# Merged expert and paged-attention phase: which value rows TensorE takes, where the sample search sits, and the order of accumulator reuse

A Trainium2 kernel in raw Bass, reviewed for correctness before it was run.

## The reference

~~~python
import math, functools
import jax, jax.numpy as jnp
from jax import lax
import numpy as np
D_MODEL = 1024
BATCH = 1
SEQ = 512
DEPTH = 1
DEC_BATCH = 8
DEC_SEQ = 1
PAST_LEN = 2048
PAGE_SIZE = 128
MLA_HEADS = 8
D_NOPE = 128
D_ROPE = 64
D_QK = D_NOPE + D_ROPE
D_V = 128
D_LATENT = 512
ROPE_THETA = 10000.0
Q_BLOCK = 128
D_INNER = 2 * D_MODEL
SSM_HEADDIM = 64
SSM_HEADS = D_INNER // SSM_HEADDIM
SSM_GROUPS = 4
D_STATE = 128
CONV_W = 4
CONV_DIM = D_INNER + 2 * SSM_GROUPS * D_STATE
SSD_CHUNK = 128
PEER_HEADS = 8
N_KEYS = 128
N_EXPERTS = N_KEYS * N_KEYS
D_KEY = 256
PEER_TOPK = 16
TOK_BLOCK = 128
N_ADA = 6
EPS = 1e-6
IN_SPLITS = (MLA_HEADS * D_QK, D_LATENT, D_ROPE, D_INNER, CONV_DIM, SSM_HEADS, D_MODEL, D_MODEL)
IN_DIM = sum(IN_SPLITS)
IN_OFFSETS = tuple(int(v) for v in np.cumsum(IN_SPLITS)[:-1])
kernel_name = "hybrid_mla_ssd_peer_adaln_step"
def rms_norm(x, g):
    x32 = x.astype(jnp.float32)
    y = x32 * lax.rsqrt(jnp.mean(x32 * x32, axis=-1, keepdims=True) + EPS)
    return (y * g.astype(jnp.float32)).astype(x.dtype)
def rope(x, pos):
    half = D_ROPE // 2
    inv = ROPE_THETA ** (-jnp.arange(half, dtype=jnp.float32) / half)
    ang = pos.astype(jnp.float32)[:, None] * inv[None, :]
    ang = ang.reshape(ang.shape[:1] + (1,) * (x.ndim - 3) + ang.shape[1:])
    cos = jnp.cos(ang).astype(x.dtype)
    sin = jnp.sin(ang).astype(x.dtype)
    x1, x2 = x[..., :half], x[..., half:]
    return jnp.concatenate([x1 * cos - x2 * sin, x2 * cos + x1 * sin], axis=-1)
def mla_keys(ckv, kpe, w_uk, g_k):
    k_nope = jnp.einsum('...c,chd->...hd', ckv, w_uk)
    k_pe = jnp.broadcast_to(kpe[..., None, :], k_nope.shape[:-1] + (D_ROPE,))
    return rms_norm(jnp.concatenate([k_nope, k_pe], axis=-1), g_k)
def mla_prompt(q, ckv, kpe, w_uk, w_uv, g_k):
    b, s = q.shape[:2]
    k = mla_keys(ckv, kpe, w_uk, g_k)
    qb_len = math.gcd(s, Q_BLOCK)
    nblk = s // qb_len
    q_blocks = jnp.moveaxis(q.reshape(b, nblk, qb_len, MLA_HEADS, D_QK), 1, 0)
    starts = jnp.arange(nblk, dtype=jnp.int32) * qb_len
    key_pos = jnp.arange(s, dtype=jnp.int32)
    scale = D_QK ** -0.5
    def one_block(args):
        qi, s0 = args
        q_pos = s0 + jnp.arange(qb_len, dtype=jnp.int32)
        sc = jnp.einsum('bqhd,bkhd->bhqk', qi, k).astype(jnp.float32) * scale
        sc = jnp.where(key_pos[None, :] <= q_pos[:, None], sc, -jnp.inf)
        p = jax.nn.softmax(sc, axis=-1).astype(ckv.dtype)
        o_lat = jnp.einsum('bhqk,bkc->bqhc', p, ckv)
        return jnp.einsum('bqhc,chv->bqhv', o_lat, w_uv)
    o = lax.map(one_block, (q_blocks, starts))
    return jnp.moveaxis(o, 0, 1).reshape(b, s, MLA_HEADS * D_V)
def mla_sample(q, ckv, kpe, cache_ckv, cache_kpe, page_table, w_uk, w_uv, g_k):
    db, t = q.shape[:2]
    past = page_table.shape[1] * cache_ckv.shape[1]
    key_pos = jnp.arange(past + t, dtype=jnp.int32)
    q_pos = past + jnp.arange(t, dtype=jnp.int32)
    mask = key_pos[None, :] <= q_pos[:, None]
    scale = D_QK ** -0.5
    def one_seq(args):
        qi, ckv_i, kpe_i, pages = args
        ckv_all = jnp.concatenate([cache_ckv[pages].reshape(past, D_LATENT), ckv_i], axis=0)
        kpe_all = jnp.concatenate([cache_kpe[pages].reshape(past, D_ROPE), kpe_i], axis=0)
        k = mla_keys(ckv_all, kpe_all, w_uk, g_k)
        sc = jnp.einsum('qhd,khd->hqk', qi, k).astype(jnp.float32) * scale
        sc = jnp.where(mask[None], sc, -jnp.inf)
        p = jax.nn.softmax(sc, axis=-1).astype(ckv_all.dtype)
        o_lat = jnp.einsum('hqk,kc->qhc', p, ckv_all)
        return jnp.einsum('qhc,chv->qhv', o_lat, w_uv)
    o = lax.map(one_seq, (q, ckv, kpe, page_table))
    return o.reshape(db, t, MLA_HEADS * D_V)
def causal_conv(xbc, conv_state, w, bias):
    t = xbc.shape[1]
    xpad = jnp.concatenate([conv_state, xbc], axis=1)
    y = bias
    for k in range(CONV_W):
        y = y + xpad[:, k:k + t] * w[k]
    return jax.nn.silu(y), xpad[:, -(CONV_W - 1):]
def ssd_scan(x, dt, a, bmat, cmat, h0):
    b, t = x.shape[:2]
    r = SSM_HEADS // SSM_GROUPS
    q = math.gcd(t, SSD_CHUNK)
    nc = t // q
    def chunks(z):
        return jnp.moveaxis(z.reshape((b, nc, q) + z.shape[2:]), 1, 0)
    xs = (chunks(x.astype(jnp.float32).reshape(b, t, SSM_GROUPS, r, SSM_HEADDIM)),
          chunks(dt.reshape(b, t, SSM_GROUPS, r)),
          chunks(bmat.astype(jnp.float32)),
          chunks(cmat.astype(jnp.float32)))
    a_gr = a.reshape(SSM_GROUPS, r)
    causal = jnp.tril(jnp.ones((q, q), dtype=bool))
    def step(h, inp):
        xc, dtc, bc, cc = inp
        acs = jnp.cumsum(dtc * a_gr, axis=1)
        seg = acs[:, :, None] - acs[:, None, :]
        decay = jnp.exp(jnp.where(causal[None, :, :, None, None], seg, -jnp.inf))
        cb = jnp.einsum('bign,bjgn->bijg', cc, bc)
        w = cb[..., None] * decay * dtc[:, None]
        y_diag = jnp.einsum('bijgr,bjgrp->bigrp', w, xc)
        y_off = jnp.einsum('bign,bgrpn->bigrp', cc, h) * jnp.exp(acs)[..., None]
        to_end = jnp.exp(acs[:, -1:] - acs) * dtc
        h_new = jnp.exp(acs[:, -1])[..., None, None] * h + jnp.einsum('bjgn,bjgr,bjgrp->bgrpn', bc, to_end, xc)
        return h_new, y_diag + y_off
    h_init = h0.astype(jnp.float32).reshape(b, SSM_GROUPS, r, SSM_HEADDIM, D_STATE)
    h_fin, ys = lax.scan(step, h_init, xs)
    y = jnp.moveaxis(ys, 0, 1).reshape(b, t, SSM_HEADS, SSM_HEADDIM)
    return y, h_fin.reshape(b, SSM_HEADS, SSM_HEADDIM, D_STATE)
def ssm_branch(z, xbc_raw, dt_raw, conv_state, ssm_state, conv_w, conv_b, dt_bias, a_log, d_skip, g_ssm):
    xbc, new_conv = causal_conv(xbc_raw, conv_state, conv_w, conv_b)
    b, t = xbc.shape[:2]
    xs, bm, cm = jnp.split(xbc, [D_INNER, D_INNER + SSM_GROUPS * D_STATE], axis=-1)
    xs = xs.reshape(b, t, SSM_HEADS, SSM_HEADDIM)
    bm = bm.reshape(b, t, SSM_GROUPS, D_STATE)
    cm = cm.reshape(b, t, SSM_GROUPS, D_STATE)
    dt = jax.nn.softplus(dt_raw.astype(jnp.float32) + dt_bias.astype(jnp.float32))
    a = -jnp.exp(a_log.astype(jnp.float32))
    y, new_ssm = ssd_scan(xs, dt, a, bm, cm, ssm_state)
    y = y + d_skip.astype(jnp.float32)[:, None] * xs.astype(jnp.float32)
    y = y.reshape(b, t, D_INNER).astype(z.dtype)
    y = rms_norm(y * jax.nn.silu(z), g_ssm)
    return y, new_conv, new_ssm.astype(ssm_state.dtype)
def peer_ffn(h, wq, keys1, keys2, u_tab, v_tab):
    shp = h.shape
    tok = h.reshape(-1, D_MODEL)
    n = tok.shape[0]
    tok = jnp.pad(tok, ((0, (-n) % TOK_BLOCK), (0, 0)))
    blocks = tok.reshape(-1, TOK_BLOCK, D_MODEL)
    half = D_KEY // 2
    def one_block(hb):
        qh = (hb @ wq).reshape(TOK_BLOCK, PEER_HEADS, D_KEY)
        s1 = jnp.einsum('thd,hnd->thn', qh[..., :half], keys1).astype(jnp.float32)
        s2 = jnp.einsum('thd,hnd->thn', qh[..., half:], keys2).astype(jnp.float32)
        v1, i1 = lax.top_k(s1, PEER_TOPK)
        v2, i2 = lax.top_k(s2, PEER_TOPK)
        cand = (v1[..., :, None] + v2[..., None, :]).reshape(TOK_BLOCK, PEER_HEADS, PEER_TOPK * PEER_TOPK)
        cid = (i1[..., :, None] * N_KEYS + i2[..., None, :]).reshape(TOK_BLOCK, PEER_HEADS, PEER_TOPK * PEER_TOPK)
        top_s, j = lax.top_k(cand, PEER_TOPK)
        ids = jnp.take_along_axis(cid, j, axis=-1)
        g = jax.nn.softmax(top_s, axis=-1).astype(hb.dtype)
        act = jax.nn.gelu(jnp.einsum('thkd,td->thk', u_tab[ids], hb), approximate=False)
        return jnp.einsum('thk,thkd->td', g * act, v_tab[ids])
    out = lax.map(one_block, blocks).reshape(-1, D_MODEL)[:n]
    return out.reshape(shp)
def trunk_layer(x, c, positions, conv_state, ssm_state, attend, lp):
    b, t = x.shape[:2]
    ada = (c @ lp['w_ada'] + lp['b_ada'])[:, None, :]
    sh1, sc1, gt1, sh2, sc2, gt2 = jnp.split(ada, N_ADA, axis=-1)
    h = rms_norm(x, lp['g_mix']) * (1 + sc1) + sh1
    proj = h @ lp['w_in']
    q_raw, ckv_raw, kpe_raw, z, xbc_raw, dt_raw, gate_a, gate_b = jnp.split(proj, IN_OFFSETS, axis=-1)
    q = q_raw.reshape(b, t, MLA_HEADS, D_QK)
    q = rms_norm(jnp.concatenate([q[..., :D_NOPE], rope(q[..., D_NOPE:], positions)], axis=-1), lp['g_q'])
    ckv = rms_norm(ckv_raw, lp['g_ckv'])
    kpe = rope(kpe_raw, positions)
    o_a = attend(q, ckv, kpe)
    y_b, new_conv, new_ssm = ssm_branch(z, xbc_raw, dt_raw, conv_state, ssm_state, lp['conv_w'], lp['conv_b'],
                                        lp['dt_bias'], lp['a_log'], lp['d_skip'], lp['g_ssm'])
    merged = jax.nn.sigmoid(gate_a) * (o_a @ lp['w_br_a']) + jax.nn.sigmoid(gate_b) * (y_b @ lp['w_br_b'])
    x = x + gt1 * (merged @ lp['w_out'])
    h2 = rms_norm(x, lp['g_ffn']) * (1 + sc2) + sh2
    x = x + gt2 * peer_ffn(h2, lp['peer_wq'], lp['peer_keys1'], lp['peer_keys2'], lp['peer_u'], lp['peer_v'])
    return x, ckv, kpe, new_conv, new_ssm
def setup_inputs(seed: int = 0) -> dict:
    key = jax.random.key(seed)
    ks = iter(jax.random.split(key, 48))
    def nrm(shape, scale):
        return jax.random.normal(next(ks), shape, jnp.float32) * scale
    def gain(shape):
        return 1.0 + nrm(shape, 0.02)
    n_pages = PAST_LEN // PAGE_SIZE
    n_used = DEC_BATCH * n_pages
    n_pool = n_used + n_used // 4
    page_table = jax.random.permutation(next(ks), n_pool)[:n_used].reshape(DEC_BATCH, n_pages).astype(jnp.int32)
    dt0 = jnp.exp(jax.random.uniform(next(ks), (DEPTH, SSM_HEADS), jnp.float32, math.log(1e-3), math.log(1e-1)))
    return {
        'x_prompt': nrm((BATCH, SEQ, D_MODEL), 1.0),
        'x_sample': nrm((DEC_BATCH, DEC_SEQ, D_MODEL), 1.0),
        'c_prompt': nrm((BATCH, D_MODEL), 1.0),
        'c_sample': nrm((DEC_BATCH, D_MODEL), 1.0),
        'cache_ckv': nrm((DEPTH, n_pool, PAGE_SIZE, D_LATENT), 1.0),
        'cache_kpe': nrm((DEPTH, n_pool, PAGE_SIZE, D_ROPE), 1.0),
        'page_table': page_table,
        'state_conv': nrm((DEPTH, DEC_BATCH, CONV_W - 1, CONV_DIM), 1.0),
        'state_ssm': nrm((DEPTH, DEC_BATCH, SSM_HEADS, SSM_HEADDIM, D_STATE), 0.5),
        'w_ada': nrm((DEPTH, D_MODEL, N_ADA * D_MODEL), 0.5 * D_MODEL ** -0.5),
        'b_ada': nrm((DEPTH, N_ADA * D_MODEL), 0.01),
        'g_mix': gain((DEPTH, D_MODEL)),
        'w_in': nrm((DEPTH, D_MODEL, IN_DIM), D_MODEL ** -0.5),
        'g_q': gain((DEPTH, D_QK)),
        'g_ckv': gain((DEPTH, D_LATENT)),
        'w_uk': nrm((DEPTH, D_LATENT, MLA_HEADS, D_NOPE), D_LATENT ** -0.5),
        'w_uv': nrm((DEPTH, D_LATENT, MLA_HEADS, D_V), D_LATENT ** -0.5),
        'g_k': gain((DEPTH, D_QK)),
        'conv_w': nrm((DEPTH, CONV_W, CONV_DIM), CONV_W ** -0.5),
        'conv_b': nrm((DEPTH, CONV_DIM), 0.01),
        'dt_bias': dt0 + jnp.log(-jnp.expm1(-dt0)),
        'a_log': jnp.log(jax.random.uniform(next(ks), (DEPTH, SSM_HEADS), jnp.float32, 1.0, 16.0)),
        'd_skip': 1.0 + nrm((DEPTH, SSM_HEADS), 0.1),
        'g_ssm': gain((DEPTH, D_INNER)),
        'w_br_a': nrm((DEPTH, MLA_HEADS * D_V, D_MODEL), (MLA_HEADS * D_V) ** -0.5),
        'w_br_b': nrm((DEPTH, D_INNER, D_MODEL), D_INNER ** -0.5),
        'w_out': nrm((DEPTH, D_MODEL, D_MODEL), D_MODEL ** -0.5),
        'g_ffn': gain((DEPTH, D_MODEL)),
        'peer_wq': nrm((DEPTH, D_MODEL, PEER_HEADS * D_KEY), D_MODEL ** -0.5),
        'peer_keys1': nrm((DEPTH, PEER_HEADS, N_KEYS, D_KEY // 2), (D_KEY // 2) ** -0.5),
        'peer_keys2': nrm((DEPTH, PEER_HEADS, N_KEYS, D_KEY // 2), (D_KEY // 2) ** -0.5),
        'peer_u': nrm((DEPTH, N_EXPERTS, D_MODEL), D_MODEL ** -0.5),
        'peer_v': nrm((DEPTH, N_EXPERTS, D_MODEL), 0.5),
    }
def reference(x_prompt, x_sample, c_prompt, c_sample, cache_ckv, cache_kpe, page_table, state_conv, state_ssm,
              w_ada, b_ada, g_mix, w_in, g_q, g_ckv, w_uk, w_uv, g_k, conv_w, conv_b, dt_bias, a_log, d_skip,
              g_ssm, w_br_a, w_br_b, w_out, g_ffn, peer_wq, peer_keys1, peer_keys2, peer_u, peer_v):
    past = page_table.shape[1] * cache_ckv.shape[2]
    pos_p = jnp.arange(x_prompt.shape[1], dtype=jnp.int32)
    pos_s = past + jnp.arange(x_sample.shape[1], dtype=jnp.int32)
    xp, xs = x_prompt, x_sample
    ckv_p, kpe_p, conv_p, ssm_p = [], [], [], []
    ckv_s, kpe_s, conv_s, ssm_s = [], [], [], []
    for l in range(DEPTH):
        lp = {'w_ada': w_ada[l], 'b_ada': b_ada[l], 'g_mix': g_mix[l], 'w_in': w_in[l], 'g_q': g_q[l],
              'g_ckv': g_ckv[l], 'conv_w': conv_w[l], 'conv_b': conv_b[l], 'dt_bias': dt_bias[l],
              'a_log': a_log[l], 'd_skip': d_skip[l], 'g_ssm': g_ssm[l], 'w_br_a': w_br_a[l], 'w_br_b': w_br_b[l],
              'w_out': w_out[l], 'g_ffn': g_ffn[l], 'peer_wq': peer_wq[l], 'peer_keys1': peer_keys1[l],
              'peer_keys2': peer_keys2[l], 'peer_u': peer_u[l], 'peer_v': peer_v[l]}
        zero_conv = jnp.zeros((xp.shape[0], CONV_W - 1, CONV_DIM), xp.dtype)
        zero_ssm = jnp.zeros((xp.shape[0], SSM_HEADS, SSM_HEADDIM, D_STATE), state_ssm.dtype)
        attend_p = functools.partial(mla_prompt, w_uk=w_uk[l], w_uv=w_uv[l], g_k=g_k[l])
        xp, a1, a2, a3, a4 = trunk_layer(xp, c_prompt, pos_p, zero_conv, zero_ssm, attend_p, lp)
        ckv_p.append(a1); kpe_p.append(a2); conv_p.append(a3); ssm_p.append(a4)
        attend_s = functools.partial(mla_sample, cache_ckv=cache_ckv[l], cache_kpe=cache_kpe[l],
                                     page_table=page_table, w_uk=w_uk[l], w_uv=w_uv[l], g_k=g_k[l])
        xs, b1, b2, b3, b4 = trunk_layer(xs, c_sample, pos_s, state_conv[l], state_ssm[l], attend_s, lp)
        ckv_s.append(b1); kpe_s.append(b2); conv_s.append(b3); ssm_s.append(b4)
    return (xp, xs, jnp.stack(ckv_p), jnp.stack(kpe_p), jnp.stack(conv_p), jnp.stack(ssm_p),
            jnp.stack(ckv_s), jnp.stack(kpe_s), jnp.stack(conv_s), jnp.stack(ssm_s))
_drawn_inputs = setup_inputs
def setup_inputs(seed=0):
    import zlib
    import numpy as np
    out = dict(_drawn_inputs(seed))
    spreads = {}
    factors = {'cache_ckv': 3.886,
     'cache_kpe': 4.429,
     'b_ada': 2.888,
     'g_q': 8.0,
     'g_ckv': 2.855,
     'g_k': 8.0,
     'conv_b': 3.793,
     'd_skip': 3.542,
     'g_ssm': 4.558,
     'g_ffn': 3.065}
    for name, (base, spread) in spreads.items():
        noise = np.random.default_rng([zlib.crc32(name.encode()), seed]).standard_normal(out[name].shape)
        drawn = base * np.exp(spread * noise) if base else spread * noise
        out[name] = __import__('jax').numpy.asarray(drawn.astype(out[name].dtype))
    for name, factor in factors.items():
        out[name] = (out[name] * factor).astype(out[name].dtype)
    return out
~~~

## The kernel before

This version deadlocked:

~~~text
DeadlockException: Deadlock detected!
simulate(): machine quiescent with 8 timeline(s) still parked — deadlock:
  core 0 I-12012: parked on SemWait { wait: SyncWait { sync_type: semaphore, id: 152, ant_name: Some("mix_v_used3"), wait_mode: sem_ge_imm, wait_value: Some(1), wait_reg: None }, receive_overhead_ns: 8 }
  core 0 I-17359: parked on SemWait { wait: SyncWait { sync_type: semaphore, id: 122, ant_name: Some("mix_keys_copied"), wait_mode: sem_ge_imm, wait_value: Some(5), wait_reg: None }, receive_overhead_ns: 12 }
  core 0 I-21466: parked on SemWait { wait: SyncWait { sync_type: semaphore, id: 140, ant_name: Some("mix_u_used3"), wait_mode: sem_ge_imm, wait_value: Some(4), wait_reg: None }, receive_overhead_ns: 8 }
  core 0 I-21468: parked on DeviceAcquire { device: Engine { engine: Activation, component: WAIT_STAGE }, role: OTHER, parts: DeviceParts { mask: 65535, mode: 0 } }
  core 0 I-24716: parked on SemWait { wait: SyncWait { sync_type: semaphore, id: 135, ant_name: Some("mix_u_in2"), wait_mode: sem_ge_imm, wait_value: Some(64), wait_reg: None }, receive_overhead_ns: 7 }
  core 0 I-24719: parked on DeviceAcquire { device: Engine { engine: DVE, component: WAIT_STAGE }, role: OTHER, parts: DeviceParts { mask: 65535, mode: 0 } }
  core 0 I-29650: parked on DeviceAcquire { device: Engine { engine: DVE, component: WAIT_STAGE }, role: OTHER, parts: DeviceParts { mask: 65535, mode: 0 } }
[cut]
~~~

Parts that the change does not touch are left out, as marked.

~~~python
from contextlib import ExitStack, contextmanager
import numpy as np
import concourse.bass as bass
from concourse import mybir
F32 = mybir.dt.float32
I32 = mybir.dt.int32
F32R = mybir.dt.float32r
U32 = mybir.dt.uint32
ALU = mybir.AluOpType
ACT = mybir.ActivationFunctionType
X = mybir.AxisListType.X
P = 128
D = 1024
KD = D // P
TP = 512
TS = 8
T = TP + TS
TT = TP // P
H = 8
NOPE, ROPE, DV, LAT = 128, 64, 128, 512
DQK = NOPE + ROPE
KL = LAT // P
PAST, PAGE = 2048, 128
NT = PAST // PAGE
DI, HD, SH, G, N = 2048, 64, 32, 4, 128
KI = DI // P
CD = DI + 2 * G * N
KC = CD // P
CW = 4
PH, NK, DK, TK = 8, 128, 256, 16
SL = PH * TK
IN = H * DQK + LAT + ROPE + DI + CD + SH + 2 * D
EPS = 1e-6
HALF = T // 2
NEG = -1e30
C_Q, C_CKV, C_KPE, C_Z, C_XBC, C_DT, C_GA, C_GB = 0, 12, 16, 17, 33, 57, 58, 66
# ... lines 37 to 43 left out
class Mem:
    def __init__(self, nc, ctx, tag):
        self.nc, self.ctx, self.tag = nc, ctx, tag
    def sb(self, name, shape, dt=F32):
        return self.ctx.enter_context(self.nc.sbuf_tensor(f"{self.tag}_{name}", shape, dt))
    def ps(self, name, shape, dt=F32):
        return self.ctx.enter_context(self.nc.psum_tensor(f"{self.tag}_{name}", shape, dt))
    def sem(self, name):
        return self.nc.alloc_semaphore(f"{self.tag}_{name}")
# ... lines 53 to 99 left out
def conditioning(nc, A, K):
    NG = 6 * D // 512
# ... lines 102 to 147 left out
def modulated(nc, K, tag, load, x, gain, shift_at, scale_at, out, outT, prompt=True, samples=True):
    NP = TT if prompt else 0
    tiles = [P] * NP + [TS] * samples
    NA = len(tiles)
# ... lines 152 to 264 left out
SCALE = float(DQK) ** -0.5
# ... lines 266 to 556 left out
XB, XC_ = KI, KI + G
NR = TS * (CW - 1)
LAST = CW - 1 + TS
def convolution(nc, A, K, S, h_hi, h_lo, proj, outs):
    with ExitStack() as ctx:
        m = Mem(nc, ctx, "cnv")
        NB = 3
        NP = NR + CW + 1
# ... lines 565 to 577 left out
        PC = KC // 2
        w_view = A["w_in"].rearrange("l (k p) n -> p (l k) n", p=P)
        AT_KPE, AT_XBC, AT_DT = H * DQK + LAT, IN - 2 * D - SH - CD, IN - 2 * D - SH
# ... lines 581 to 651 left out
        def _(dve):
            then = Chain(dve, chain)
            AHEAD = 3
# ... lines 655 to 681 left out
def prompt_scan(nc, A, K, S, h_hi, h_lo, proj, acs_dram, outs):
    HP = SH // G
    GATES = 2 * D // P
    EACH = GATES // TT
    with ExitStack() as ctx:
# ... lines 687 to 710 left out
        TOKENS, CB, Y, GROWTH, USES = 0, 5, 6, 10, 14
# ... lines 712 to 887 left out
def sample_scan(nc, A, K, S, h_hi, h_lo, proj, acs_dram, outs):
    ORDER = 9
    with ExitStack() as ctx:
# ... lines 891 to 898 left out
        CHUNKS = list(range(C_Q, C_KPE)) + list(range(C_Z, C_XBC))
# ... lines 900 to 904 left out
        NB = 2
        st, tmp = m.sb("st", [P, NB, KI, N]), m.sb("tmp", [P, KI, N])
        NR_ = 2 * TS + 1
# ... lines 908 to 921 left out
        TURN, SPREAD = 5, 6
# ... lines 923 to 1064 left out
def gated_norm(nc, A, K, S, proj):
    with ExitStack() as ctx:
        m = Mem(nc, ctx, "gtn")
        NB = 3
# ... lines 1069 to 1115 left out
WQ = 2 * P
BIG = -3.0e38
# ... lines 1118 to 1210 left out
GS = 4
UR, VR, NPG = 4, 8, 24
LAG, BEHIND = 6, 2
SQUARES, PAGE_LAG = 3, 5
FIRST_PAGE, PAGE_SPAN = 40, 384
PE_EVERY = 8
UNITS, PARTS = TT * PH, 16
NSLOT, EXTRA = TT * SL, TK // 2
PAGES = TS * NT
QW = H
WX = QW + H * NOPE + QW
def after(eng, sem, n):
    if n > 0:
        eng.wait_ge(sem, n)
# ... lines 1225 to 1231 left out
def search_part(dve, find, found, shifted, exped, chosen, i, p, s, ids, gate):
    s2, v, at, at_f, cand, cand2, best, j, part, part_f, hot, picked, exps, total, count = (find[k] for k in (
        "s2", "v", "at", "at_f", "cand", "cand2", "best", "j", "part", "part_f", "hot", "picked", "exps", "total", "count"))
    flat = lambda tile: tile[:, :, :].rearrange("p a b -> p (a b)")
    wide = [P, 2, TK, TK]
    after(dve, found, PARTS * i + p)
    if p == 0:
        dve.max(v[:, 0, 0:8], s[:, 0, :])
        dve.max(v[:, 1, 0:8], s[:, 1, :]).then_inc(found, 1)
    elif p == 1:
        for side in range(2):
# ... lines 1243 to 1245 left out
    elif p == 2:
        dve.max(v[:, 0, 8:16], s2[:, 0, :])
        dve.max(v[:, 1, 8:16], s2[:, 1, :]).then_inc(found, 1)
    elif p == 3:
        dve.max_index(at[:, 0, 8:16], v[:, 0, 8:16], s2[:, 0, :])
# ... lines 1251 to 1255 left out
    elif p == 5:
        dve.max(best[:, 0:8], flat(cand)).then_inc(found, 1)
    elif p == 6:
        dve.max_index(j[:, 0:8], best[:, 0:8], flat(cand))
        dve.match_replace(flat(cand2), best[:, 0:8], flat(cand), BIG).then_inc(found, 1)
    elif p == 7:
        dve.max(best[:, 8:16], flat(cand2)).then_inc(found, 1)
    elif p == 8:
        dve.max_index(j[:, 8:16], best[:, 8:16], flat(cand2)).then_inc(found, 1)
# ... lines 1265 to 1283 left out
def experts(nc, A, K, L, parts, D_, outs):
    with ExitStack() as ctx:
# ... lines 1286 to 1288 left out
        dots, coef, diag = m.sb("dots", [P, 2, SL]), m.sb("coef", [P, 2, SL]), m.sb("diag", [P, 2, P])
        sc = m.sb("sc", [P, UNITS, 2, NK])
        find = search_buffers(m)
        ss2, ms2, rms2, rstd2 = (m.sb(n, [P, TT]) for n in ("ss2", "ms2", "rms2", "rstd2"))
# ... lines 1293 to 1322 left out
        STEP = P + TS
        q_wide = e.sb("q_wide", [P, 2, PH, STEP])
        flat2 = lambda ap: ap.rearrange("p a b n -> p (a b n)")
        w_uv = flat2(sc[:, 0:16]).rearrange("p (k n) -> p k n", k=KL)
        gate1_s = flat2(sc[0:TS, 16:20])
# ... lines 1328 to 1331 left out
        gain_s = add_s
        third = lambda tile, a, n: tile.rearrange("p k d -> p (k d)")[:, a:a + n]
        wq_s = [flat2(sc[:, 0:16]).rearrange("p (k n) -> p k n", k=KD),
                third(w_a[:, :, :], 0, 4096).rearrange("p (k n) -> p k n", k=KD),
# ... lines 1336 to 1341 left out
        psT, psK, psN, psO, psV = bank[0], bank[1], (bank[2], bank[3], bank[4]), bank[5], pair[3]
        S = m.sem
        x1_in, gain_in, add_in, const_in, table_in, wx_in = [S(f"x1_in{t}") for t in range(TT)], S("gain_in"), S("add_in"), S("const_in"), S("table_in"), S("wx_in")
        squared2, meaned2, rooted2, chain = S("squared2"), S("meaned2"), S("rooted2"), S("chain")
        normed, h2_turned, h2_copied, h2_stored = S("normed"), S("h2_turned"), S("h2_copied"), S("h2_stored")
        wq_in, keys_in = [S(f"wq_in{b}") for b in range(2)], [S(f"keys_in{b}") for b in range(2)]
        keys_turned, keys_copied, q_summed, q_copied, scored, s_copied = (S(n) for n in (
            "keys_turned", "keys_copied", "q_summed", "q_copied", "scored", "s_copied"))
        counted, zeroed, found, shifted, exped, chosen = (S(n) for n in ("counted", "zeroed", "found", "shifted", "exped", "chosen"))
        u_in, u_used = [S(f"u_in{k}") for k in range(UR)], [S(f"u_used{k}") for k in range(UR)]
        v_in, v_used = [S(f"v_in{k}") for k in range(VR)], [S(f"v_used{k}") for k in range(VR)]
        gelued, weighted, diag_made, acc_merged, x1b_in, y_made, y_stored, h2_in, held = (S(n) for n in (
            "gelued", "weighted", "diag_made", "acc_merged", "x1b_in", "y_made", "y_stored", "h2_in", "held"))
        page_in = [S(f"page_in{r}") for r in range(NPG // 4)]
        (turned, copied, keyed, drained, q_set, meaned, rooted, topped, top_turned, diag8_made, top_spread, lowered, exped_p,
         sums_made, sums_spread, shared, weighed, o_copied, o_turned, o_made) = (S(n) for n in (
             "turned", "copied", "keyed", "drained", "q_set", "meaned", "rooted", "topped", "top_turned", "diag8_made", "top_spread",
             "lowered", "exped_p", "sums_made", "sums_spread", "shared", "weighed", "o_copied", "o_turned", "o_made"))
        (uv_in, a_in, out_in, gate1_in, scale_in, shift_in, muls_made, x1s_in, wqs_in, keyss_in, gate2s_in) = (S(n) for n in (
            "uv_in", "a_in", "out_in", "gate1_in", "scale_in", "shift_in", "muls_made", "x1s_in", "wqs_in", "keyss_in", "gate2s_in"))
        (valued, oTs_copied, merged, ms_made, mixed, x1s_made, squared_s, meaned_s, rooted_s, normed_s, turned_s, h2Ts_copied,
         keyss_turned, keyss_copied, qs_summed, wide_zeroed, qs_spread, ss_scored, ss_copied, halved, spread_s, gelued_s,
         weighted_s, mixed_s, ys_made, ys_stored) = (S(n) for n in (
             "valued", "oTs_copied", "merged", "ms_made", "mixed", "x1s_made", "squared_s", "meaned_s", "rooted_s", "normed_s", "turned_s",
             "h2Ts_copied", "keyss_turned", "keyss_copied", "qs_summed", "wide_zeroed", "qs_spread", "ss_scored", "ss_copied", "halved",
             "spread_s", "gelued_s", "weighted_s", "mixed_s", "ys_made", "ys_stored"))
        block = ctx.enter_context(nc.Block())
        u_rows, v_rows = A["peer_u"].rearrange("l e d -> (l e) d"), A["peer_v"].rearrange("l e d -> (l e) d")
        wide = lambda name: A[name].rearrange("l (k p) n -> p (l k) n", p=P)
        heads = lambda name: A[name].rearrange("l (k p) h d -> p (l k) (h d)", p=P)
        key_rows = [A[name].rearrange("l h n d -> n (l h) d") for name in ("peer_keys1", "peer_keys2")]
        ada_row = lambda i: D_["ada"][TS:TS + 1, i * D:(i + 1) * D].to_broadcast([P, D])
        ada_s = lambda i: D_["ada"][0:TS, i * D:(i + 1) * D]
        score_of = lambda unit: sc[:, unit]
        score_rows = sc[:, :, :, :].rearrange("p (t h) s n -> p t h s n", t=TT)
        page_slot = [FIRST_PAGE + g * PAGE_SPAN // PAGES for g in range(PAGES)]
        page_at = {x: g for g, x in enumerate(page_slot)}
        square_at = {x + SQUARES: g for g, x in enumerate(page_slot)}
        end = [page_slot[(q + 1) * NT - 1] + PAGE_LAG for q in range(TS)]
        ending = lambda x, behind: [q for q in range(TS) if end[q] + behind == x]
        TAIL = end[-1] + 17
        XEND = NSLOT + EXTRA + LAG + 8
        by_pe = lambda x: x % PE_EVERY == 3
        on_pe = [x for x in range(NSLOT) if by_pe(x)]
        pe_index = {x: d for d, x in enumerate(on_pe)}
        last_on_pe = [max(x for x in on_pe if x // SL == t) for t in range(TT)]
        first_on_pe = [min(x for x in on_pe if x // SL == t) for t in range(TT)]
        def parts_at(x):
            found_ = [(1, p) for p in range(PARTS) if p // 2 == x]
            if x >= PARTS // 2 and (x - PARTS // 2) // PARTS + 2 < UNITS:
                found_.append(((x - PARTS // 2) // PARTS + 2, (x - PARTS // 2) % PARTS))
            return found_
        exps_at = {PARTS * (i - 2) + PARTS // 2 + 9: i for i in range(2, UNITS)}
        exps_at[4] = 1
        head_at = {1: -1, 2: 4, 3: 10, 4: 15, 5: 21, 6: 27, 7: 33}
        SAMPLE_SEARCH = TAIL + 39
        @block.sync
        def _(sp):
            for t in range(TT):
                sp.dma_start(x1e[:, t, :], D_["x1"][t]).then_inc(x1_in[t], 16)
            sp.dma_start(gain2[:, :], A["g_ffn"].to_broadcast([P, D])).then_inc(gain_in, 16)
            sp.dma_start(mul2[:, :], ada_row(4)).then_inc(gain_in, 16)
            sp.dma_start(add2[:, :], ada_row(3)).then_inc(add_in, 16)
            def query_weights(h):
                if h >= 2:
                    sp.wait_ge(q_summed, 2 * (h - 1))
                    sp.wait_ge(keys_turned, h - 1)
                sp.dma_start(wq[:, h % 2], wide("peer_wq")[:, :, h * WQ:(h + 1) * WQ]).then_inc(wq_in[h % 2], 16)
                for side in range(2):
                    sp.dma_start(keys[:, h % 2, side, :], key_rows[side][:, h, :]).then_inc(keys_in[h % 2], 16)
            query_weights(0)
            query_weights(1)
            sp.dma_start(table[:, :], A["page_table"].rearrange("b n -> (b n)").unsqueeze(0)).then_inc(table_in, 16)
            sp.dma_start(gate2[:, :], ada_row(5)).then_inc(const_in, 16)
            sp.dma_start(wx[:, :, QW:QW + H * NOPE], heads("w_uk")).then_inc(wx_in, 16)
            sp.dma_start(x1s[:, :], A["x_sample"].rearrange("b t d -> (b t) d")).then_inc(x1s_in, 16)
            for t in range(2, TT):
                sp.wait_ge(normed, t + 1)
                sp.dma_start(D_["h2"][t], x1e[:, t, :]).then_inc(h2_stored, 16)
            for h in range(2, PH):
                query_weights(h)
            sp.wait_ge(table_in, 16)
            sp.wait_ge(scored, PH)
            for g in range(PAGES):
                if g >= NPG:
                    sp.wait_ge(weighed, (g - NPG) // NT + 1)
                if g == PAGES - 24:
                    sp.wait_ge(found, PARTS * 16)
                    sp.dma_start(w_uv, heads("w_uv")).then_inc(uv_in, 16)
                page = sp.value_load(table[0:1, g:g + 1], min_val=0, max_val=A["cache_ckv"].shape[1] - 1)
                sp.dma_start(ckv[:, g % NPG, :], A["cache_ckv"][0, bass.ds(page, 1)].rearrange("a p c -> (a p) c")).then_inc(page_in[g % NPG // 4], 16)
                sp.dma_start(kpe[:, g % NPG, :], A["cache_kpe"][0, bass.ds(page, 1)].rearrange("a p c -> (a p) c")).then_inc(page_in[g % NPG // 4], 16)
            sp.wait_ge(found, PARTS * 24)
            sp.dma_start(gate1_s, ada_s(2)).then_inc(gate1_in, 16)
            sp.dma_start(mul_s, ada_s(4)).then_inc(scale_in, 16)
            sp.wait_ge(y_stored, 16 * (TT - 1))
            sp.dma_start(gain_s, A["g_ffn"].to_broadcast([TS, D])).then_inc(scale_in, 16)
            sp.wait_ge(weighed, TS)
# ... lines 1440 to 1451 left out
        def _(pool):
# ... lines 1453 to 1458 left out
            for x in range(NSLOT + EXTRA + BEHIND):
                if x == TAIL + 8:
                    hold(weighed, TS)
                    pool.memset(q_wide[:, :, :, :], 0.0).then_inc(wide_zeroed, 1)
                if x < NSLOT + EXTRA:
                    if x % TK == 0 and x < NSLOT:
                        hold(chosen, x // TK + 1)
                    if x == NSLOT:
# ... lines 1467 to 1481 left out
        def _(pe):
            for t in range(TT):
                src = h2[:, t, :] if t < 2 else x1e[:, t, :]
                for c in range(2):
                    j = 2 * t + c
                    pe.wait_ge(normed, t + 1)
                    after(pe, h2_copied, j - 1)
                    for k in range(4):
                        last = pe.transpose(bank[6 * (j % 2)][:, k * P:(k + 1) * P], src[:, (4 * c + k) * P:(4 * c + k + 1) * P], K["ident"][:, :])
                    last.then_inc(h2_turned, 1)
            for h in range(PH):
                pe.wait_ge(keys_in[h % 2], 32 * (h // 2 + 1))
                after(pe, keys_copied, h)
                for side in range(2):
                    last = pe.transpose(bank[1][:, side * P:(side + 1) * P], keys[:, h % 2, side, :], K["ident"][:, :])
# ... lines 1497 to 1500 left out
                for side in range(2):
                    after(pe, q_copied, 2 * (h - 1) + side + 1)
                    for k in range(KD):
                        last = pe.matmul(bank[2 + side][:, :], wq[:, h % 2, k, side * P:(side + 1) * P], h2T[:, k, :], start=(k == 0), stop=(k == KD - 1))
                    last.then_inc(q_summed, 1)
                pe.wait_ge(keys_copied, h + 1)
                pe.wait_ge(q_copied, 2 * h + 2)
                after(pe, s_copied, 2 * h)
                for t in range(TT):
                    for side in range(2):
# ... lines 1511 to 1513 left out
            def turn(g):
                r = g % NPG
                pe.wait_ge(page_in[r // 4], 128 * (g // NPG + 1))
                after(pe, copied, 2 * g)
                for k in range(KL):
                    pe.transpose(psT[:, k * P:(k + 1) * P], ckv[:, r, k * P:(k + 1) * P], K["ident"][:, :])
                pe.transpose(psK[0:ROPE, 0:P], kpe[:, r, :], K["ident"][:, :]).then_inc(turned, 1)
            def page_keys(g):
# ... lines 1522 to 1529 left out
                for j, (lo, hi) in enumerate(ranges):
                    after(pe, drained, 3 * (g - 1) + j + 1)
                    to = psN[j][:, QW * odd * (j == 0):QW * odd * (j == 0) + hi - lo]
                    for k in range(KL):
                        last = pe.matmul(to, ckvT[:, g % 2, k, :], wx[:, k, lo:hi], start=(k == 0), stop=(k == KL - 1))
                        if k == 0 and j == 2 * odd:
                            pe.matmul(psN[0][:, 0:QW] if not odd else psN[2][:, 256:256 + QW], kpeT[:, g % 2, :], L["q_rope"][:, b, :],
                                      start=False, stop=False)
                    last.then_inc(keyed, 1)
            def expert_row(x):
                t, r = x // SL, x % VR
                pe.wait_ge(v_in[r], 16 * (x // VR + 1))
                if x < NSLOT:
                    d = pe_index[x]
                    pe.wait_ge(diag_made, d + 1)
                    if x == first_on_pe[t]:
                        after(pe, acc_merged, t)
                    for c in range(2):
                        last = pe.matmul(psV[:, c, :], diag[:, d % 2, :], v[:, r, c * 512:(c + 1) * 512], start=(x == first_on_pe[t]),
# ... lines 1549 to 1654 left out
        def _(act):
# ... lines 1656 to 1688 left out
            def page_copy(g):
                act.wait_ge(turned, g + 1)
                after(act, keyed, 3 * (g - 1))
                act.activation(ckvT[:, g % 2].rearrange("p k n -> p (k n)"), psT, ACT.Copy).then_inc(copied, 1)
                act.activation(kpeT[:, g % 2, :], psK[0:ROPE, 0:P], ACT.Copy).then_inc(copied, 1)
            def page_squares(g):
                b, t, odd = g // NT, g % NT, g // NT % 2
                after(act, meaned, b - 1)
                after(act, drained, 3 * g)
                act.activation(kpe_sq[:, :], kpe[:, g % NPG, :], ACT.Square, accum_out=kss[:, b % 2, t:t + 1])
                for j in range(3):
# ... lines 1700 to 1706 left out
            for x in range(XEND):
                if x % GS == GS - 1 and x < NSLOT:
                    half, at = x // SL % 2, x % SL - (GS - 1)
                    act.wait_ge(u_used[x % UR], x // UR + 1)
                    act.activation(coef[:, half, at:at + GS], dots[:, half, at:at + GS], ACT.Gelu).then_inc(gelued, 1)
                if x - 3 >= 0 and x - 3 in pe_index:
                    y = x - 3
                    d = pe_index[y]
# ... lines 1715 to 1727 left out
                if x in page_at:
                    g = page_at[x]
                    if g + 1 < PAGES:
                        page_copy(g + 1)
                    if g % NT == 1 and 2 <= g // NT + 1 < TS:
                        b = g // NT + 1
                        act.wait_ge(keyed, 3 * NT * (b - 1))
# ... lines 1735 to 1749 left out
                for t in range(TT):
# ... lines 1751 to 1753 left out
                    if x == (t + 1) * SL + LAG + 2:
                        act.wait_ge(y_made, t + 1)
                        act.dma_start(outs["y_p"][0, t * P:(t + 1) * P, :], h2[:, t % 2, :]).then_inc(y_stored, 16)
                    if x == (t + 1) * SL + LAG + 12 and t + 2 < TT:
                        act.wait_ge(y_stored, 16 * (t + 1))
                        act.dma_start(h2[:, t % 2, :], D_["h2"][t + 2]).then_inc(h2_in, 16)
                if x == TAIL + 3:
                    act.wait_ge(valued, 1)
                    act.activation(oT_s[:, :, :].rearrange("p h b -> p (h b)"), bank[2][:, 0:H * TS], ACT.Copy).then_inc(oTs_copied, 1)
                if x == TAIL + 18:
                    act.wait_ge(x1s_made, 1)
                    act.activation(pair[0][0:TS].rearrange("p c n -> p (c n)"), x1s[:, :], ACT.Square, accum_out=ss_s[:, :]).then_inc(squared_s, 1)
                if x == TAIL + 20:
                    act.wait_ge(meaned_s, 1)
                    act.activation(rms_s[:, :], ms_s[:, :], ACT.Sqrt).then_inc(rooted_s, 1)
                if x == TAIL + 24:
                    act.wait_ge(turned_s, 1)
                    act.activation(h2T_s[:, :, :].rearrange("p k b -> p (k b)"), bank[2][:, 0:KD * TS], ACT.Copy).then_inc(h2Ts_copied, 1)
                    for c in range(4):
                        act.wait_ge(keyss_turned, c + 1)
                        act.activation(keysT_s[:, 4 * c:4 * c + 4, :], bank[c % 2][:, :].rearrange("p (j n) -> p j n", j=4), ACT.Copy).then_inc(keyss_copied, 1)
                if x == TAIL + 35:
                    act.wait_ge(qs_summed, 1)
                    act.wait_ge(wide_zeroed, 1)
                    for side in range(2):
                        for at in (0, PH * TS):
                            act.activation(q_wide[:, side, :, at:at + TS], bank[4][:, 0:2 * PH * TS].rearrange("p (h s b) -> p s h b", h=PH, s=2)[:, side], ACT.Copy).then_inc(qs_spread, 1)
                if x == TAIL + 38:
                    act.wait_ge(ss_scored, 1)
                    act.activation(s_s[:, :, :], bank[3][:, 0:2 * NK].rearrange("p (s n) -> p s n", s=2), ACT.Copy).then_inc(ss_copied, 1)
                if x == SAMPLE_SEARCH + 5:
                    act.wait_ge(shifted, UNITS + 1)
                    act.activation(find["exps"][:, :], find["exps"][:, :], ACT.Exp, accum_out=find["total"][:, :]).then_inc(exped, 1)
                if NSLOT <= x < NSLOT + EXTRA and x % GS == GS - 1:
                    k = x - NSLOT - (GS - 1)
                    act.wait_ge(u_used[x % UR], x // UR + 1)
                    act.activation(coef_s[:, k:k + GS], coef_s[:, k:k + GS], ACT.Gelu).then_inc(gelued_s, 1)
            act.wait_ge(ys_made, 1)
            act.dma_start(outs["y_s"].rearrange("b t d -> (b t) d"), x1s[:, :]).then_inc(ys_stored, 16)
            act.wait_ge(y_stored, 16 * TT)
            act.wait_ge(ys_stored, 16)
        @block.vector
        def _(dve):
            then = Chain(dve, chain)
            dve.wait_ge(counted, 1)
            dve.tensor_copy(find["count"][:, :], find["count_i"][:, :])
            dve.wait_ge(zeroed, 2)
            dve.tensor_copy(newpad[0:TS, :, :], L["new"][:, :, :])
            dve.tensor_reduce(sel[:, :], K["ident"][:, :].rearrange("p (g r) -> p r g", g=4)[:, 0:H, :], X, ALU.add)
            dve.tensor_reduce(mine[:, :], K["ident"][:, :].rearrange("p (j b) -> p b j", b=TS), X, ALU.add)
            dve.tensor_copy(mineT[:, :, :], K["ident"][0:TS, 0:TS].unsqueeze(1).to_broadcast([TS, P // TS, TS]))
            dve.wait_ge(gain_in, 32)
            dve.scalar_tensor_tensor(mul2[:, :], mul2[:, :], 1.0, gain2[:, :], ALU.add, ALU.mult)
            dve.wait_ge(squared2, TT)
            dve.tensor_scalar(ms2[:, :], ss2[:, :], 1.0 / D, EPS, ALU.mult, ALU.add).then_inc(meaned2, 1)
            dve.wait_ge(rooted2, 1)
            then(dve.reciprocal(rstd2[:, :], rms2[:, :]))
            dve.wait_ge(add_in, 16)
            for t in range(TT):
                to = h2[:, t, :] if t < 2 else x1e[:, t, :]
                then(dve.scalar_tensor_tensor(to, x1e[:, t, :], rstd2[:, t:t + 1], mul2[:, :], ALU.mult, ALU.mult))
                dve.tensor_tensor(to, to, add2[:, :], ALU.add).then_inc(normed, 1)
            def search(i, p):
                if p == 0 and i < UNITS:
                    dve.wait_ge(s_copied, 2 * (i % PH) + i // PH // 2 + 1)
                if i < UNITS:
                    search_part(dve, find, found, shifted, exped, chosen, i, p, score_of(i), ids[:, i // PH, i % PH * TK:(i % PH + 1) * TK],
                                gate[:, i // PH, i % PH * TK:(i % PH + 1) * TK])
                else:
                    search_part(dve, find, found, shifted, exped, chosen, i, p, s_s, ids_s[:, :], gate_s[:, :])
            for p in range(PARTS):
                search(0, p)
            dve.wait_ge(const_in, 16)
            def add(x):
                t, r = x // SL, x % VR
                c = coef[:, t % 2, x % SL:x % SL + 1]
                dve.wait_ge(v_in[r], 16 * (x // VR + 1))
                if x % SL == 0:
                    dve.tensor_scalar(acc[:, :], v[:, r, :], c, None, ALU.mult).then_inc(v_used[r], 1)
                else:
                    before = x - 1 - by_pe(x - 1)
                    dve.wait_ge(v_used[before % VR], before // VR + 1)
                    dve.scalar_tensor_tensor(acc[:, :], v[:, r, :], c, acc[:, :], ALU.mult, ALU.add).then_inc(v_used[r], 1)
            def finish(t):
                last = (t + 1) * SL - 1
                last -= by_pe(last)
                dve.wait_ge(v_used[last % VR], last // VR + 1)
                dve.wait_ge(v_used[last_on_pe[t] % VR], last_on_pe[t] // VR + 1)
                dve.tensor_tensor(acc[:, :], acc[:, :], psV[:, :, :].rearrange("p c n -> p (c n)"), ALU.add).then_inc(acc_merged, 1)
                dve.wait_ge(acc_merged, t + 1)
                then(dve.tensor_tensor(acc[:, :], acc[:, :], gate2[:, :], ALU.mult))
                dve.wait_ge(x1b_in, 16 * (t + 1))
                dve.tensor_tensor(h2[:, t % 2, :], h2[:, t % 2, :], acc[:, :], ALU.add).then_inc(y_made, 1)
            for x in range(XEND):
                for i, p in parts_at(x):
                    search(i, p)
                for q in ending(x, 0):
                    dve.wait_ge(drained, 3 * NT * (q + 1))
                    dve.tensor_tensor(rstd[:, :, :], ss[:, q % 2], kss[:, q % 2].unsqueeze(2).to_broadcast([P, NT, H]), ALU.add).then_inc(meaned, 1)
                for q in ending(x, 2):
                    dve.wait_ge(rooted, q + 1)
                    then(dve.reciprocal(rstd[:, :, :], rstd[:, :, :]))
                    after(dve, weighed, q)
                    dve.tensor_tensor(s[:, 0:NT, 0:H], raw[:, q % 2], rstd[:, :, :], ALU.mult)
                    then(dve.tensor_copy(s[:, NT, 0:H], newpad[:, q, :]))
                    dve.tensor_reduce(top[:, :], s[:, :, 0:H].rearrange("p t h -> p h t"), X, ALU.max).then_inc(topped, 1)
                for q in ending(x, 4):
                    dve.wait_ge(top_turned, q + 1)
                    then(dve.tensor_reduce(top_row[:, :], psO[0:H, 0:P], X, ALU.max))
                    dve.tensor_scalar(diag8[:, :], K["ident"][0:H, 0:H], top_row[:, :], None, ALU.mult).then_inc(diag8_made, 1)
                for q in ending(x, 6):
                    dve.wait_ge(top_spread, q + 1)
                    dve.tensor_tensor(s[:, :, 0:H], s[:, :, 0:H], psO[:, 128:128 + H].unsqueeze(1).to_broadcast([P, NT + 1, H]), ALU.subtract).then_inc(lowered, 1)
                for q in ending(x, 8):
                    dve.wait_ge(exped_p, q + 1)
                    dve.tensor_reduce(part_sum[:, :], s[:, :, 0:H].rearrange("p t h -> p h t"), X, ALU.add).then_inc(sums_made, 1)
                for q in ending(x, 10):
                    dve.wait_ge(sums_spread, q + 1)
                    dve.reciprocal(share[:, :], psO[:, 0:H]).then_inc(shared, 1)
                for q in ending(x, 16):
                    dve.wait_ge(o_turned, q + 1)
                    dve.wait_ge(shared, q + 1)
                    dve.tensor_tensor(L["o_lat"][:, q, :].rearrange("p (k h) -> p k h", h=H), psO[:, 0:KL * H].rearrange("p (k h) -> p k h", h=H),
                                      share[:, :].unsqueeze(1).to_broadcast([P, KL, H]), ALU.mult).then_inc(o_made, 1)
                if x == TAIL + 2:
                    dve.wait_ge(scale_in, 32)
                    dve.scalar_tensor_tensor(mul_s, mul_s, 1.0, gain_s, ALU.add, ALU.mult).then_inc(muls_made, 1)
                if x == TAIL + 9:
                    dve.wait_ge(merged, 1)
                    dve.tensor_tensor(mT_s[:, :, :].rearrange("p k b -> p (k b)"), bank[3][:, 0:KD * TS], parts["gate_a"][:, :, :].rearrange("p k b -> p (k b)"), ALU.mult).then_inc(chain, 1)
                    then.n += 1
                if x == TAIL + 10:
                    dve.wait_ge(chain, then.n)
                    dve.tensor_tensor(mT_s[:, :, :], mT_s[:, :, :], parts["b"][:, :, :], ALU.add).then_inc(ms_made, 1)
                if x == TAIL + 16:
                    dve.wait_ge(mixed, 1)
                    dve.wait_ge(gate1_in, 16)
                    flat = pair[0][0:TS].rearrange("p c n -> p (c n)")
                    dve.tensor_tensor(flat, flat, gate1_s, ALU.mult).then_inc(chain, 1)
                    then.n += 1
                if x == TAIL + 17:
                    dve.wait_ge(chain, then.n)
                    dve.wait_ge(x1s_in, 16)
                    dve.tensor_tensor(x1s[:, :], x1s[:, :], pair[0][0:TS].rearrange("p c n -> p (c n)"), ALU.add).then_inc(x1s_made, 1)
                if x == TAIL + 19:
                    dve.wait_ge(squared_s, 1)
                    dve.tensor_scalar(ms_s[:, :], ss_s[:, :], 1.0 / D, EPS, ALU.mult, ALU.add).then_inc(meaned_s, 1)
                if x == TAIL + 21:
                    dve.wait_ge(rooted_s, 1)
                    dve.wait_ge(muls_made, 1)
                    then(dve.reciprocal(rstd_s[:, :], rms_s[:, :]))
                    dve.scalar_tensor_tensor(h2_s, x1s[:, :], rstd_s[:, :], mul_s, ALU.mult, ALU.mult).then_inc(chain, 1)
                    then.n += 1
                if x == TAIL + 22:
                    dve.wait_ge(chain, then.n)
                    dve.wait_ge(shift_in, 16)
                    dve.tensor_tensor(h2_s, h2_s, add_s, ALU.add).then_inc(normed_s, 1)
                if SAMPLE_SEARCH <= x < SAMPLE_SEARCH + PARTS // 2:
                    if x == SAMPLE_SEARCH:
                        dve.wait_ge(ss_copied, 1)
                    search(UNITS, 2 * (x - SAMPLE_SEARCH))
                    search(UNITS, 2 * (x - SAMPLE_SEARCH) + 1)
                if x == SAMPLE_SEARCH + PARTS // 2:
                    dve.wait_ge(found, PARTS * (UNITS + 1))
                    for lo, hi, cols in ((0, P // 2, slice(0, EXTRA)), (P // 2, P, slice(EXTRA, TK))):
                        dve.tensor_copy(ids_half[lo:hi, :], ids_s[lo:hi, cols]).then_inc(halved, 1)
                        then(dve.tensor_copy(gate_half[lo:hi, :], gate_s[lo:hi, cols]))
                if x < NSLOT + EXTRA:
                    t, slot, r = x // SL, x % SL, x % UR
                    dve.wait_ge(u_in[r], 16 * (x // UR + 1))
                    if x < NSLOT:
                        if slot == 0 and t >= 2:
                            dve.wait_ge(h2_in, 16 * (t - 1))
                        dve.tensor_tensor_reduce(u[:, r, :], u[:, r, :], h2[:, t % 2, :], 1.0, 0.0, ALU.mult, ALU.add, dots[:, t % 2, slot:slot + 1]).then_inc(u_used[r], 1)
                    else:
                        k = x - NSLOT
                        dve.wait_ge(spread_s, 1)
                        dve.tensor_tensor_reduce(u[:, r, :], u[:, r, :], pair[0][:, :, :].rearrange("p c n -> p (c n)"), 1.0, 0.0, ALU.mult, ALU.add,
                                                 coef_s[:, k:k + 1]).then_inc(u_used[r], 1)
                if x >= GS + 1 and (x - GS - 1) % GS == 0:
                    g = (x - GS - 1) // GS
                    half, at = g * GS // SL % 2, g * GS % SL
                    if g < NSLOT // GS:
                        dve.wait_ge(gelued, g + 1)
                        if at % TK == 0:
                            dve.wait_ge(found, PARTS * (g * GS // TK + 1))
                        dve.tensor_tensor(coef[:, half, at:at + GS], coef[:, half, at:at + GS], gate[:, g * GS // SL, at:at + GS], ALU.mult).then_inc(weighted, 1)
                    elif g < (NSLOT + EXTRA) // GS:
# ... lines 1942 to 1947 left out
                if 0 <= y < NSLOT:
                    if y % GS == 0:
                        dve.wait_ge(weighted, y // GS + 1)
                    if not by_pe(y):
                        add(y)
                    if y % SL == SL - 1:
# ... lines 1954 to 2050 left out
def step(nc, A, outs, D_):
    with ExitStack() as whole:
        m = Mem(nc, whole, "all")
        K = {name: m.sb(name, shape) for name, shape in (
            ("ident", [P, P]), ("ones", [P, P]), ("eps", [P, 1]))}
        L = {"q_lat": m.sb("q_lat", [P, KL, TS, H]), "q_rope": m.sb("q_rope", [ROPE, TS, H]), "new": m.sb("new", [TS, TS, H]),
# ... lines 2057 to 2059 left out
        with ExitStack() as front:
# ... lines 2061 to 2065 left out
            S = {"x": m.sb("x", [P, KC, T]), "skip": m.sb("skip", [P, KI]), "g_ssm": m.sb("g_ssm", [P, KI]),
# ... lines 2067 to 2091 left out
            with ExitStack() as part:
                part.enter_context(own_semaphores(nc))
                n = Mem(nc, part, "mla")
                M = {"ckvT": n.sb("ckvT", [P, KL, T]), "kpeT": n.sb("kpeT", [ROPE, T]), "kpe_sq": n.sb("kpe_sq", [ROPE, T]),
# ... lines 2096 to 2105 left out
            W = {"w_out": m.sb("w_out", [P, KD, D])}
# ... lines 2107 to 2126 left out
_INS = ['x_prompt', 'x_sample', 'c_prompt', 'c_sample', 'cache_ckv', 'cache_kpe', 'page_table', 'state_conv', 'state_ssm',
        'w_ada', 'b_ada', 'g_mix', 'w_in', 'g_q', 'g_ckv', 'w_uk', 'w_uv', 'g_k', 'conv_w', 'conv_b', 'dt_bias', 'a_log',
        'd_skip', 'g_ssm', 'w_br_a', 'w_br_b', 'w_out', 'g_ffn', 'peer_wq', 'peer_keys1', 'peer_keys2', 'peer_u', 'peer_v']
_OUTS = [('y_p', (1, TP, D)), ('y_s', (TS, 1, D)), ('ckv_p', (1, 1, TP, LAT)), ('kpe_p', (1, 1, TP, ROPE)),
         ('conv_p', (1, 1, CW - 1, CD)), ('ssm_p', (1, 1, SH, HD, N)), ('ckv_s', (1, TS, 1, LAT)), ('kpe_s', (1, TS, 1, ROPE)),
         ('conv_s', (1, TS, CW - 1, CD)), ('ssm_s', (1, TS, SH, HD, N))]
def rope_tables():
# ... lines 2134 to 2136 left out
    angle = np.tile(inv[:, None] * pos[None, :], (2, 1))
    return np.cos(angle).astype(np.float32), np.sin(angle).astype(np.float32)
def kernel(**inputs):
# ... lines 2140 to 2145 left out
    def give(name, a):
        arrays[f"in_{name}"] = a
        A[name] = nc.dram_tensor(f"in_{name}", a.shape, _mybir.dt.from_np(a.dtype), kind="ExternalInput").ap()
# ... lines 2149 to 2153 left out
    outs = {name: nc.dram_tensor(f"out_{name}", shape, F32, kind="ExternalOutput").ap() for name, shape in _OUTS}
    D_ = {name: nc.dram_tensor(f"keep_{name}", shape, dt, kind="Internal").ap() for name, shape, dt in (
# ... lines 2156 to 2161 left out
~~~

## The change

The change breaks the wait cycles in the `experts` phase. TensorE takes every eighth value row only from `FIRST_PAGE` on, when its query and key heads are behind it, and VectorE accumulates the earlier rows itself. The sample batch's top-k search moves behind the last prompt unit's search, so the shared `found` chain runs in unit order. The first accumulate of each token tile also waits until the previous tile's output has consumed `acc`.

~~~diff
--- before.py
+++ after.py
@@ -1380,9 +1380,9 @@
         end = [page_slot[(q + 1) * NT - 1] + PAGE_LAG for q in range(TS)]
         ending = lambda x, behind: [q for q in range(TS) if end[q] + behind == x]
         TAIL = end[-1] + 17
         XEND = NSLOT + EXTRA + LAG + 8
-        by_pe = lambda x: x % PE_EVERY == 3
+        by_pe = lambda x: x >= FIRST_PAGE and x % PE_EVERY == 3
         on_pe = [x for x in range(NSLOT) if by_pe(x)]
         pe_index = {x: d for d, x in enumerate(on_pe)}
         last_on_pe = [max(x for x in on_pe if x // SL == t) for t in range(TT)]
         first_on_pe = [min(x for x in on_pe if x // SL == t) for t in range(TT)]
@@ -1393,9 +1393,9 @@
             return found_
         exps_at = {PARTS * (i - 2) + PARTS // 2 + 9: i for i in range(2, UNITS)}
         exps_at[4] = 1
         head_at = {1: -1, 2: 4, 3: 10, 4: 15, 5: 21, 6: 27, 7: 33}
-        SAMPLE_SEARCH = TAIL + 39
+        SAMPLE_SEARCH = max(TAIL + 39, PARTS * (UNITS - 2) + PARTS // 2 + 1)
         @block.sync
         def _(sp):
             for t in range(TT):
                 sp.dma_start(x1e[:, t, :], D_["x1"][t]).then_inc(x1_in[t], 16)
@@ -1828,8 +1828,9 @@
                 t, r = x // SL, x % VR
                 c = coef[:, t % 2, x % SL:x % SL + 1]
                 dve.wait_ge(v_in[r], 16 * (x // VR + 1))
                 if x % SL == 0:
+                    after(dve, y_made, t)
                     dve.tensor_scalar(acc[:, :], v[:, r, :], c, None, ALU.mult).then_inc(v_used[r], 1)
                 else:
                     before = x - 1 - by_pe(x - 1)
                     dve.wait_ge(v_used[before % VR], before // VR + 1)
~~~

## The check

The check is the build for the chip, then a run in the instruction-level simulator with its race detector on. The run must end, and the outputs must be finite and agree with the reference within bounds. The ways it can end:

A. it passes
B. a data race: two accesses to the same memory (SBUF, PSUM or DRAM) that nothing orders, a PSUM bank conflict among them
C. a semaphore race: a wait that different increments can meet, or an increment or clear that is not ordered with a wait and can change what the wait sees
D. deadlock or hang: instructions wait on each other for ever, whether the build finds the cycle, the simulator stops, or the run times out
E. NaN or inf turns up in an output or on the way
F. wrong values: finite, but they differ from the reference by more than the check allows
G. a read of memory that was never written or still holds another tile's data, or an access out of bounds
H. the build refuses the kernel: no space, an operand or instruction that the hardware rules do not allow, or a check of the builder such as low-precision accumulation
I. the chip stops the program with an error

## The review, before the run

**The old cycle.** TensorE finishes all eight heads before any `expert_row`. ScalarE serves those heads at slots up to `head_at[7] = 33`. The old `by_pe(3)` gave row 3 to TensorE, so the gather for row 11 (GpSimd, x=13) needed `v_used[3] >= 1`. VectorE then starved at x=14 (`u_in2 >= 64`), and ScalarE stopped at x=15 (`u_used3 >= 4`), ahead of the copy that TensorE awaited (`keys_copied >= 5`). This matches the dump. The first TensorE row is now 43, after all head work, so this cycle is gone.

**Row 43 onward.**
- `weighted >= 11` comes from VectorE at x=45, using the gelu of ScalarE x=43.
- `diag` for row 43 is made at ScalarE x=46. The gather of row 43 is issued at GpSimd x=45, after `v_used[3] >= 5` (row 35, VectorE x=41).
- Row 51's gather at x=53 is the first that needs a TensorE row. With `expert_row` about `LAG` behind, nothing points backward.

**`v_used[3]` has two incrementers.** VectorE adds 1 for rows 3, 11, 19, 27 and 35; TensorE adds from row 43. Row 43 waits `v_in[3] >= 96`, whose DMA follows `v_used[3] >= 5`, so the increments are ordered. `finish(0)` waits `v_used[3] >= 16` for row 123, which is 123//8+1. `before` in `add` gives 35 for add(36) and 42 for add(44); both are right.

**Accumulation in `psV`.** `start=(x == first_on_pe[t])` moves to row 43 for t=0. Later tiles wait `acc_merged`. Any earlier ScalarE copy from these banks precedes `diag_made` in ScalarE order, so the first write is safe.

**Sample search.** `end[q] = 90+48q`, so `TAIL = 443` and the old start was 482. Unit 31 runs its parts at x=472..487. The sample's first part waits `found >= 512`, so 482 would have blocked VectorE on its own later work. The new value is max(482, 489) = 489. ScalarE's exp at 494 follows parts 8 and 9 at 493, and unit 31's exp is at 482. The halves are copied at 497, before the extra rows at 512.

**`acc` reuse.** `finish(t-1)` reads `acc` in the `h2` add and increments `y_made`. The next `tensor_scalar` overwrote `acc` with no wait covering that read. `after(dve, y_made, t)` waits on an increment issued earlier by the same engine, so it cannot block, and it closes that hazard.

**Pages.** Page g+24 waits `weighed`, and the (g-24)//16+1 count matches the 16-page sequences. Each `page_in` semaphore gets eight DMAs, 128 per round, and the next round starts only after the previous one was consumed. The last partial round covers whole groups.

**Tail.** The chain from `merged` through `mixed`, `x1s_made`, `squared_s`, `rooted_s` and `normed_s` to `ss_copied` moves forward in slot number on the visible engines. The `gain_s` load waits for `y_stored` at 48 (ScalarE x=392) and is needed at x=445. GpSimd's hold on `weighed` at 451 needs no later gather.

**Numerics and shapes.** The change only moves 5 rows from a TensorE sum to a VectorE sum. `q_wide` with `STEP = 136` puts head h at columns 8h and 64+8h of its block, without overlap.

**Least trust.** The hidden ScalarE lines that reuse `diag[:, d % 2]` must count by row (`on_pe[d-2]`, x//VR+1). A count by d on `v_used[3]` would now be five too low. The hidden SP loads for the sample weights come next: a wait there on the last units' `found` would starve TensorE and close a new cycle. The old run stopped near slot 15, so everything later is unproven in that run. Every visible suspicion closes, and the visible formulas count by row.

Chances: A 0.45, B 0.20, C 0.04, D 0.16, E 0.02, F 0.07, G 0.03, H 0.02, I 0.01.

Forecast: A

## The result

The version passed the check. It also gave the right result on a Trainium2 chip.

## Why

The earlier run decides the first point. In code order TensorE finishes the loop over all heads before any `expert_row`. ScalarE reaches head 4 at slot 15 (`head_at[4]`), after the gelu of that slot.

With the old `by_pe`, row 3 belonged to TensorE. The dump shows these waits:
- `v_used3 >= 1` is the gather of row 11, which takes row 3's slot (`VR = 8`).
- `u_in2 >= 64` is VectorE at slot 14, and its gather stands behind row 11's gather.
- `u_used3 >= 4` is ScalarE at slot 15, which needs VectorE's slot 15.
- `keys_copied >= 5` is TensorE, which needs the head that ScalarE serves later in slot 15.

TensorE's row 3 stands behind that last wait, so the cycle closes.

**First TensorE row.** `x >= FIRST_PAGE and x % PE_EVERY == 3` makes it row 43. Row 51's gather is the first to need a TensorE row, and `head_at[7] = 33` is well past by then. A start at row 19 would still close the cycle by the same count: row 27's gather would stop VectorE at slot 30 and ScalarE at slot 31, before 33 (not run).

**`v_used[3]`.** VectorE now frees rows 3, 11, 19, 27 and 35; TensorE frees row 43 onward. The waits count by row: `last_on_pe[t] // VR + 1` is 16 for row 123. TensorE's first increment is ordered after VectorE's five. Row 43's wait `v_in[r], 16 * (x // VR + 1)` needs 96, and the sixth DMA follows the slot's fifth release. A wait counted by `pe_index` would be five too low (not run).

**`before` and `psV`.** `before = x - 1 - by_pe(x - 1)` uses the same lambda, so `add(4)` now waits for row 3, a VectorE row, and `add(44)` still skips 43. `start=(x == first_on_pe[t])` follows too, so tile 0's sum opens at row 43. A literal row 3 there would have left tile 0 without a starting matmul (not run).

**Sample search.** The old start was `TAIL + 39` = 482. Unit 31 runs at slots 472 to 487, so VectorE has issued 31·16 + 11 = 507 parts when the sample's first part waits for `found` 512. The five missing parts come later in VectorE's own order, so it would have waited on itself. The earlier run stopped near slot 15 and never reached this. The new start is 489, and unit 31's last part is already issued.

**`acc`.** `finish` reads `acc` in the add that increments `y_made`. The next tile's `tensor_scalar` overwrites it. `after(dve, y_made, t)` orders the two and cannot block if `finish(t-1)` comes first in VectorE's order, as the visible `y % SL == SL - 1` branch suggests. For t = 0 it adds no wait.

**Not settled.** The three edits were run only together. No run shows the sample-search deadlock alone, nor whether the detector flags `acc` without the new wait. The `diag` reuse on ScalarE and the gather waits on GpSimd are in lines left out; the evidence for them is the pass and the chip run, and for the gather waits also the dump's `v_used3 >= 1`.

## On a chip

The Trainium skill's page "PSUM — Partial Sum Buffer" says that the written-bits persist, within a process, from whatever ran before on the core and that a wrong accumulation start gives bad numbers without an error. For the tile sums in `psV` the code answers this with `start=(x == first_on_pe[t])`, and the chip run gave the right result. Whether other bit states or other DMA timings matter is not shown.

## The review in hindsight

The forecast was right, at 0.45. The step that decided it was rebuilding the old cycle from the dump, then counting that the first TensorE row is 43 and that ScalarE serves the last head at slot 33. Two more counts carried weight: the sample search at 482 against unit 31's parts up to 487, and the five VectorE increments that precede TensorE's on `v_used[3]`.

The 0.20 on a data race and 0.16 on a new deadlock rested on lines left out, chiefly the reuse of `diag[:, d % 2]` and the weight loads on the sync queue. The run showed neither. The review said plainly that these were unseen and noted that the visible formulas all count by row. There is no real flaw in its counts.

## What to carry to other kernels

When a share of the work moves from one engine to another, recount every semaphore that both engines now increment, check that the waits on it count by the buffer's use and not by one engine's own index, and check that the two engines' increments are ordered. For a cycle, write each waiting instruction with its trip and ask whether the engine that must release it still has earlier work depending on the waiter. A deadlock hides everything behind it, so look past the stop for a second wait on the engine's own later work, as at `SAMPLE_SEARCH`.
